# A change to a kernel

A Trainium2 kernel in raw Bass for eight cores. Each change is traced through the code before it is run; then its result is given, and at the end why.

## The inputs

From the reference program:

~~~python
D_MODEL = 1024
BATCH = 8
SEQ = 2048
DEPTH = 2
DEC_BATCH = 128
DEC_SEQ = 4
N_MIXERS = 2
GLA_HEADS = 4
GLA_DK = D_MODEL // 2
GLA_DV = D_MODEL
GLA_DK_HEAD = GLA_DK // GLA_HEADS
GLA_DV_HEAD = GLA_DV // GLA_HEADS
GLA_GATE_RANK = 16
GLA_TAU = 16.0
GLA_CHUNK = 64
GLA_IN = 2 * GLA_DK + 2 * GLA_DV + GLA_GATE_RANK
CONV_WIDTH = 3
D_FF = 4 * D_MODEL
N_GLA = (DEPTH + 1) // 2
N_CONV = DEPTH // 2
ALPHA = (2 * DEPTH) ** 0.25
BETA = (8 * DEPTH) ** -0.25
LN_EPS = 1e-5
RMS_EPS = 1e-6
def setup_inputs(seed: int = 0) -> dict:
    key = jax.random.key(seed)
    ks = jax.random.split(key, 20)
    nrm = jax.random.normal
    f32 = jnp.float32
    return {
        "x_prompt": nrm(ks[0], (BATCH, SEQ, D_MODEL), f32),
        "x_sample": nrm(ks[1], (DEC_BATCH, DEC_SEQ, D_MODEL), f32),
        "state_gla": 0.5 * nrm(ks[2], (N_GLA, DEC_BATCH, GLA_HEADS, GLA_DK_HEAD, GLA_DV_HEAD), f32),
        "state_conv": nrm(ks[3], (N_CONV, DEC_BATCH, CONV_WIDTH - 1, D_MODEL), f32),
        "gla_w_in": nrm(ks[4], (N_GLA, D_MODEL, GLA_IN), f32) * D_MODEL ** -0.5,
        "gla_w_gate_up": nrm(ks[5], (N_GLA, GLA_GATE_RANK, GLA_DK), f32) * GLA_GATE_RANK ** -0.5,
        "gla_b_gate": 0.1 * nrm(ks[6], (N_GLA, GLA_DK), f32),
        "gla_norm_g": 1.0 + 0.01 * nrm(ks[7], (N_GLA, GLA_HEADS, GLA_DV_HEAD), f32),
        "gla_w_o": nrm(ks[8], (N_GLA, GLA_DV, D_MODEL), f32) * (GLA_DV ** -0.5 * BETA),
        "conv_w_in": nrm(ks[9], (N_CONV, D_MODEL, 3 * D_MODEL), f32) * D_MODEL ** -0.5,
        "conv_w_conv": nrm(ks[10], (N_CONV, CONV_WIDTH, D_MODEL), f32) * CONV_WIDTH ** -0.5,
        "conv_w_out": nrm(ks[11], (N_CONV, D_MODEL, D_MODEL), f32) * (D_MODEL ** -0.5 * BETA),
        "mlp_w_up": nrm(ks[12], (DEPTH, D_MODEL, D_FF), f32) * D_MODEL ** -0.5,
        "mlp_w_down": nrm(ks[13], (DEPTH, D_FF, D_MODEL), f32) * (D_FF ** -0.5 * BETA),
        "ln1_g": 1.0 + 0.01 * nrm(ks[14], (DEPTH, D_MODEL), f32),
        "ln1_b": 0.01 * nrm(ks[15], (DEPTH, D_MODEL), f32),
        "ln2_g": 1.0 + 0.01 * nrm(ks[16], (DEPTH, D_MODEL), f32),
        "ln2_b": 0.01 * nrm(ks[17], (DEPTH, D_MODEL), f32),
    }
~~~

## The kernel

This version passes the check below. Parts that the changes do not touch are left out, as marked.

~~~python
import numpy as np
from contextlib import ExitStack
import concourse.bass as bass
import concourse.mybir as mybir
from concourse.bass_utils import run_bass_kernel_spmd
F32 = mybir.dt.float32
BF16 = mybir.dt.bfloat16
AF = mybir.ActivationFunctionType
ALU = mybir.AluOpType
D = 1024
NCH = 8
NT = 512
NS = 64
NSEQ = 16
SMP = 4
ALPHA = 4.0 ** 0.25
LN_EPS = 1e-5
RMS_EPS = 1e-6
QSCALE = 128.0 ** -0.5
TAU = 16.0
NSLOT = 4
P_NG, P_CW, P_LE, P_RE, P_BG, P_TOT = 64, 72, 96, 97, 98, 102
C_ID, C_CP, C_CS, C_SEQ, C_SCAN, C_TOT = 0, 128, 256, 320, 336, 848
class Sig:
    def __init__(self, nc, stack, name, values):
        self.sem = stack.enter_context(nc.semaphore(name))
        self.n = 0
        self.values = values.setdefault(name, {})
    def tick(self, *event, by=1):
        self.n += by
        self.values[event] = self.n
        return self.sem, by
    def got(self, *event):
        return self.sem, self.values.get(event, 1)
def mlp_stages(l):
    return [n + str(l) + str(q) for q in range(4) for n in ("up", "dn")]
SLABS = ["v", "qk", "r", "wo"] + mlp_stages(0) + ["cg", "h", "bg", "co"] + mlp_stages(1)
LN_OF = {"wo": 0, "dn03": 1, "co": 2, "dn13": 3}
def linear_order():
    out = []
    def plain(name):
        for t in range(4):
            out.extend((name, t, m) for m in range(NCH))
        out.append((name, SMP, 0))
# ... lines 45 to 54 left out
LIN = linear_order()
POS = {g: i for i, g in enumerate(LIN)}
LN_TILES = [(ln, t) for ln in range(4) for t in range(5)]
LN_NAME = {v: k for k, v in LN_OF.items()}
def ln_last(ln, t):
    return POS[LN_NAME[ln], t, 0 if t == SMP else NCH - 1]
def ln_due(i, lag):
    return [(ln, t) for ln, t in LN_TILES if ln_last(ln, t) + lag == i]
LIN_END = len(LIN) + 18
def emit(nc, values):
    din = lambda name, shape: nc.dram_tensor(name, list(shape), F32, kind="ExternalInput").ap()
    dout = lambda name, shape: nc.dram_tensor(name, list(shape), F32, kind="ExternalOutput").ap()
    xt = din("xt", (128, 16896))
    sg = din("sg", (NSEQ, 4, 128, 256))
    sct = din("sct", (128, 256))
    w_in0 = din("gla_w_in", (D, 3088))
# ... lines 71 to 86 left out
    RING, XB, XF, HH, LNR, CON = (base, base + 65536, base + 99328, base + 166912, base + 200704, base + 210944)
    def at(name, shape, dt, offset):
        return nc.alloc_sbuf_tensor_at(name, list(shape), dt, offset=offset)
# ... lines 90 to 93 left out
    def tile_of(buf, t):
        if t == SMP:
            return buf[:, 16384:16896].rearrange("p (c n) -> p c n", c=NCH)
        return buf[:, t * 4096:(t + 1) * 4096].rearrange("p (c n) -> p c n", c=NCH)
    xb = [tile_of(xb_all, t) for t in range(5)]
    xf = [tile_of(xf_all, t) for t in range(5)]
    hq = [tile_of(h_all, t) for t in range(5)]
    rst = [at("rst%d" % i, (128, 512), F32, LNR + 2048 * i) for i in range(2)]
    sqt = [at("sqt%d" % i, (128, 512), F32, LNR + 4096 + 2048 * i) for i in range(2)]
    zsq = [at("zsq%d" % i, (128, 512), BF16, LNR + 8192 + 1024 * i) for i in range(2)]
    prm = at("prm_s", (128, P_TOT), F32, CON)
    prx = at("prx", (128, 52), F32, CON + 416)
    ones_ln = at("ones_ln", (128, 128), BF16, CON + 640)
    ones_rms = at("ones_rms", (128, 128), BF16, CON + 896)
    idb = at("idb", (128, 128), BF16, CON + 1152)
    tails = [at("tails%d" % i, (128, NCH, 2), F32, CON + 1408 + 64 * i) for i in range(2)]
    rss = at("rss", (128, 64), F32, CON + 1536)
    vt = [at("vt0", (128, 4, 1024), BF16, XF + 49152), at("vt1", (128, 4, 1024), BF16, XF)]
    qd = [at("qd0", (128, 4, 512), BF16, XF + 57344), at("qd1", (128, 4, 512), BF16, XF + 8192)]
    kd = [at("kd0", (128, 4, 512), BF16, XF + 61440), at("kd1", (128, 4, 512), BF16, XF + 12288)]
    e1 = [at("e1_%d" % i, (128, 512), F32, XF + 16384 + 2048 * i) for i in range(2)]
    cb = [at("cb%d" % i, (128, 512), F32, XF + 20480 + 2048 * i) for i in range(2)]
    eb = [at("eb%d" % i, (128, 512), F32, XF + 24576 + 2048 * i) for i in range(2)]
# ... lines 117 to 119 left out
    W = at("W", (128, 4, 256), F32, XF + 36864)
# ... lines 121 to 153 left out
    def qm_diag(h):
        a = qm[:, :, h, 0:4]
        return bass.AP(a.tensor, a.offset, [list(a.ap[0]), [4 * NS + 4, NSEQ], [1, 4]])
# ... lines 157 to 165 left out
    pb = [stack.enter_context(nc.psum_tensor("pb%d" % i, [128, 512], F32)) for i in range(8)]
    pb_bf = [p[:, 0:256].bitcast(BF16) for p in pb]
    col = lambda i: prm[:, i:i + 1]
    ln_g = lambda ln, c: col(16 * ln + c)
    ln_b = lambda ln, c: col(16 * ln + 8 + c)
    ag = lambda ln, c: prx[:, 8 * ln + c:8 * ln + c + 1]
    ab = lambda ln, c: prx[:, 24 + 8 * ln + c:24 + 8 * ln + c + 1]
    nbg = lambda h: prx[:, 48 + h:49 + h]
    def per_chunk(first):
        return prm[:, first:first + NCH].unsqueeze(2).to_broadcast([128, NCH, NS])
    def per_chunk4(first):
        return prm[:, first:first + NCH].unsqueeze(2).unsqueeze(3).to_broadcast([128, NCH, NSEQ, 4])
    sig = lambda name: Sig(nc, stack, name, values)
    s_cst, s_glw, s_ms, s_prx, s_idb = sig("s_cst"), sig("s_glw"), sig("s_ms"), sig("s_prx"), sig("s_idb")
    s_xb = [sig("s_xb%d" % t) for t in range(5)]
    s_xf = [sig("s_xf%d" % t) for t in range(5)]
    s_ring = [sig("s_ring%d" % i) for i in range(NSLOT)]
    s_va = sig("s_va_half")
    s_glp, s_glT, s_gtp, s_e1, s_sp = sig("s_glp"), sig("s_glT"), sig("s_gtp"), sig("s_e1"), sig("s_sp")
    s_scan, s_cml, s_cen, s_eb, s_enb = sig("s_scan"), sig("s_cml"), sig("s_cen"), sig("s_eb"), sig("s_enb")
    s_carg, s_cn, s_elf, s_Wf, s_gpd = sig("s_carg"), sig("s_cn"), sig("s_elf"), sig("s_Wf"), sig("s_gpd")
# ... lines 187 to 196 left out
    s_sq, s_hq, s_z, s_zb, s_zsq = sig("s_sq"), sig("s_hq"), sig("s_z"), sig("s_zb"), sig("s_zsq")
    s_stat, s_msq, s_var, s_lnl, s_rstd = sig("s_stat"), sig("s_msq"), sig("s_var"), sig("s_lnl"), sig("s_rstd")
    s_d, s_n, s_lxb, s_y = sig("s_d"), sig("s_n"), sig("s_lxb"), sig("s_y")
# ... lines 200 to 212 left out
    def lin_bank(i):
        return i % 5
# ... lines 215 to 217 left out
    def pe_program():
        held = {}
        def claim(b):
            if b in held:
                pe.wait_ge(*held[b])
        def gl(t, b):
            n = NS if t == SMP else NT
            claim(b)
            for c in range(NCH):
                ins = pe.matmul(pb[b][0:16, 0:n], lhsT=glw[:, c, :], rhs=xb[t][:, c, :], start=(c == 0), stop=(c == NCH - 1))
            ins.then_inc(*s_glp.tick(t))
            held[b] = s_glT.got(t)
        def core(step):
            n, stage = divmod(step, 4)
            u, blk = divmod(n, 4)
            t0 = blk * 128
            if stage == 0 and n < 16:
                claim(3)
                for h in range(4):
                    ins = pe.matmul(pb[3][:, h * 128:(h + 1) * 128], lhsT=kd[u % 2][:, h, t0:t0 + 128],
                                    rhs=qd[u % 2][:, h, t0:t0 + 128], start=True, stop=True)
                ins.then_inc(*s_scp.tick(n))
                held[3] = s_sT.got(n)
                claim(4)
                for h in range(4):
                    ins = pe.transpose(out=pb_bf[4][:, h * 128:(h + 1) * 128], in_=kd[u % 2][:, h, t0:t0 + 128], identity=idb[:])
                ins.then_inc(*s_ktp.tick(n))
                held[4] = s_kT.got(n)
            if stage == 1 and 1 <= n <= 16:
                claim(3)
                pe.wait_ge(*s_osq.got(n - 1, 1))
                for vc in range(2):
                    ins = pe.matmul(pb[3][:, :], lhsT=ones_rms[:], rhs=osq[:, vc].rearrange("p h n -> p (h n)"), start=(vc == 0),
                                    stop=(vc == 1))
                ins.then_inc(*s_rmp.tick(n - 1))
                held[3] = s_rl.got(n - 1)
            if stage == 2 and n < 16:
                pe.wait_ge(*s_kT.got(n))
                for hb in range(2):
                    claim(4 + hb)
                    for h in (2 * hb, 2 * hb + 1):
                        ins = pe.matmul(pb[4 + hb][:, (h % 2) * 256:(h % 2 + 1) * 256], lhsT=kT[n % 2][:, h * 128:(h + 1) * 128],
                                        rhs=vt[u % 2][:, blk, h * 256:(h + 1) * 256], start=True, stop=True)
                    ins.then_inc(*s_kvp.tick(n, hb))
                    held[4 + hb] = s_W.got(n, 2 * hb + 1)
            if stage == 3 and n < 16:
                pe.wait_ge(*s_sT.got(n))
                if n:
                    pe.wait_ge(*s_Sbf.got(n, 3))
                for hb in range(2):
                    claim(6 + hb)
                    for c in range(4):
                        h, vc = 2 * hb + c // 2, c % 2
                        out = pb[6 + hb][:, c * 128:(c + 1) * 128]
                        ins = pe.matmul(out, lhsT=vt[u % 2][:, blk, h * 256 + vc * 128:h * 256 + (vc + 1) * 128],
                                        rhs=sT[n % 2][:, h, :], start=True, stop=(n == 0))
                        if n:
                            ins = pe.matmul(out, lhsT=Sbf[n % 2][:, h, vc * 128:(vc + 1) * 128],
                                            rhs=qd[u % 2][:, h, t0:t0 + 128], start=False, stop=True)
                    ins.then_inc(*s_op.tick(n, hb))
                    held[6 + hb] = s_on.got(n, hb)
        pe.wait_ge(*s_ms.got())
        pe.wait_ge(*s_cst.got())
        pe.wait_ge(*s_idb.got())
        pe.wait_ge(*s_glw.got())
        rot = 0
        for u in range(4):
            pe.wait_ge(*s_xb[u].got())
            for k in range(16):
                if k == 0:
                    gl(u, rot % 3)
                    rot += 1
# ... lines 290 to 311 left out
                if k < 4:
# ... lines 313 to 317 left out
                    pe.matmul(pb[b][:, :], lhsT=wg[:, k * 128:(k + 1) * 128], rhs=glT[:, :], start=True,
                              stop=True).then_inc(*s_gtp.tick(u, k))
                    held[b] = s_e1.got(u, k)
                if u == 3 and k == 4:
# ... lines 322 to 347 left out
        held[b] = s_qk.got(SMP)
# ... lines 349 to 419 left out
        pe.wait_ge(*s_osb.got(1))
        held[6] = held[7] = s_osb.got(1)
        for c in range(NCH):
            ins = pe.transpose(out=pb[7][:, c * NS:(c + 1) * NS], in_=os_[:, c * 128:(c + 1) * 128], identity=idf[:])
        ins.then_inc(*s_otp.tick())
        held[7] = s_on.got(SMP)
        kln = 0
        for i in range(LIN_END):
            if i < len(LIN):
                name, t, m = LIN[i]
                b = lin_bank(i)
                if t == 0 and m == 0:
                    pe.wait_ge(*landed(name))
# ... lines 433 to 444 left out
                else:
                    src = xb[t]
                    if name in ("up00", "up10", "cg") and m == 0:
                        pe.wait_ge(*s_lxb.got({"up00": 0, "cg": 1, "up10": 2}[name], t, 0 if t == SMP else 7))
                if t < 4:
                    for c in range(NCH):
# ... lines 451 to 475 left out
                held[4] = s_rl.got("s")
            for ln, t in LN_TILES:
                name = LN_NAME[ln]
                if t == SMP:
                    if POS[name, t, 0] + 2 != i:
                        continue
                    bm = 6 + kln % 2
                    claim(bm)
                    claim(5)
                    pe.wait_ge(*s_zb.got(ln, t, 0))
                    pe.wait_ge(*s_zsq.got(ln, t, 0))
                    z2 = zsq[0][:, :].rearrange("p (c n) -> p c n", c=NCH)
                    for c in range(NCH):
                        pe.matmul(pb[bm][:, 0:NS], lhsT=ones_ln[:], rhs=xb[t][:, c, :], start=(c == 0), stop=(c == NCH - 1))
                    for c in range(NCH):
                        ins = pe.matmul(pb[5][:, 0:NS], lhsT=ones_ln[:], rhs=z2[:, c, :], start=(c == 0), stop=(c == NCH - 1))
                    ins.then_inc(*s_stat.tick(ln, t, 7))
                else:
                    c = i - 2 - POS[name, t, 0]
                    if not 0 <= c < NCH:
                        continue
                    bm = 6 + kln % 2
                    if c == 0:
                        claim(bm)
                        claim(5)
                    pe.wait_ge(*s_zb.got(ln, t, c))
                    pe.matmul(pb[bm][:, :], lhsT=ones_ln[:], rhs=xb[t][:, c, :], start=(c == 0), stop=(c == NCH - 1))
                    pe.wait_ge(*s_zsq.got(ln, t, c))
                    pe.matmul(pb[5][:, :], lhsT=ones_ln[:], rhs=zsq[c % 2][:, :], start=(c == 0),
                              stop=(c == NCH - 1)).then_inc(*s_stat.tick(ln, t, c))
                    if c < NCH - 1:
                        continue
                held[5] = s_var.got(ln, t)
                held[bm] = s_d.got(ln, t, 7)
                kln += 1
    def mean_bank(ln, t):
        return pb[6 + (5 * ln + t) % 2]
    def act_program():
        def core(step):
            n, stage = divmod(step, 4)
            u, blk = divmod(n, 4)
            if stage == 0 and n < 16:
                if n >= 2:
                    act.wait_ge(*s_kvp.got(n - 2, 1))
                act.wait_ge(*s_ktp.got(n))
                act.activation(out=kT[n % 2][:, :], in_=pb_bf[4], func=AF.Copy).then_inc(*s_kT.tick(n))
                if n:
                    if n >= 2:
                        act.wait_ge(*s_op.got(n - 2, 1))
                    act.wait_ge(*s_cn.got(u))
                    for h in range(4):
                        act.wait_ge(*s_W.got(n - 1, h))
                        act.activation(out=Sbf[n % 2][:, h, :], in_=W[:, h, :], func=AF.Identity,
                                       scale=cn[u % 2][:, h, blk:blk + 1]).then_inc(*s_Sbf.tick(n, h))
            if stage == 1 and 1 <= n <= 16:
                if n >= 2:
                    act.wait_ge(*s_on.got(n - 2, 1))
                act.wait_ge(*s_rmp.got(n - 1))
                act.activation(out=rsd[:, :, :].rearrange("p h n -> p (h n)"), in_=pb[3][:, :], func=AF.Ln,
                               bias=col(P_RE)).then_inc(*s_rl.tick(n - 1))
                act.wait_ge(*s_rl.got(n - 1))
                act.activation(out=rsd[:, :, :], in_=rsd[:, :, :], func=AF.Exp, scale=-0.5).then_inc(*s_rsd.tick(n - 1))
            if stage == 3 and n < 16:
                if n:
                    act.wait_ge(*s_rmp.got(n - 1))
                for hb in range(2):
                    act.wait_ge(*s_op.got(n, hb))
                    act.activation(out=osq[:, :, 2 * hb:2 * hb + 2, :].rearrange("p v h n -> p h v n"),
                                   in_=pb[6 + hb][:, :].rearrange("p (h v n) -> p h v n", h=2, v=2),
                                   func=AF.Square).then_inc(*s_osq.tick(n, hb))
        act.wait_ge(*s_cst.got())
        act.wait_ge(*s_prx.got())
        rot = 0
        bank = {}
# ... lines 550 to 630 left out
        act.activation(out=osqs[:, :, :, :].rearrange("p v h n -> p h v n"),
                       in_=pb[7][:, :].rearrange("p (h v n) -> p h v n", h=4, v=2), func=AF.Square).then_inc(*s_osq.tick(SMP))
        for i in range(LIN_END):
            if i == 1:
                act.wait_ge(*s_rmp.got("s"))
                act.activation(out=rsds[:, :, :].rearrange("p h n -> p (h n)"), in_=pb[4][:, 0:256], func=AF.Ln,
                               bias=col(P_RE)).then_inc(*s_rl.tick("s"))
                act.wait_ge(*s_rl.got("s"))
                act.activation(out=rsds[:, :, :], in_=rsds[:, :, :], func=AF.Exp, scale=-0.5).then_inc(*s_rsd.tick("s"))
            for ln, t in ln_due(i, 3):
                r = rss if t == SMP else rst[(5 * ln + t) % 2]
                nn = NS if t == SMP else NT
                if t == SMP and ln:
                    act.wait_ge(*s_n.got(ln - 1, SMP, 0))
                elif t < SMP and 5 * ln + t >= 2:
                    pl, pt = divmod(5 * ln + t - 2, 5)
                    if pt == SMP:
                        pl, pt = divmod(5 * ln + t - 4, 5)
                    act.wait_ge(*s_n.got(pl, pt, 7))
                act.wait_ge(*s_stat.got(ln, t, 7))
                act.activation(out=r[:, 0:nn], in_=mean_bank(ln, t)[:, 0:nn], func=AF.Square).then_inc(*s_msq.tick(ln, t))
                act.wait_ge(*s_var.got(ln, t))
                act.activation(out=r[:, 0:nn], in_=r[:, 0:nn], func=AF.Ln, bias=col(P_LE)).then_inc(*s_lnl.tick(ln, t))
                act.wait_ge(*s_lnl.got(ln, t))
                act.activation(out=r[:, 0:nn], in_=r[:, 0:nn], func=AF.Exp, scale=-0.5).then_inc(*s_rstd.tick(ln, t))
            for ln, t in LN_TILES:
                if t == SMP:
                    if ln_last(ln, t) + 6 == i and ln < 3:
                        act.wait_ge(*s_n.got(ln, t, 3))
                        act.activation(out=xb[t], in_=xf[t], func=AF.Copy).then_inc(*s_lxb.tick(ln, t, 0))
                    continue
                c = i - 6 - ln_last(ln, t)
                if not 0 <= c < NCH:
                    continue
                act.wait_ge(*s_n.got(ln, t, c))
                if ln < 3:
                    act.activation(out=xb[t][:, c, :], in_=xf[t][:, c, :], func=AF.Identity, scale=ln_g(ln, c),
                                   bias=ln_b(ln, c)).then_inc(*s_lxb.tick(ln, t, c))
                else:
                    act.activation(out=xf[t][:, c, :], in_=xf[t][:, c, :], func=AF.Identity, scale=ln_g(ln, c),
                                   bias=ln_b(ln, c)).then_inc(*s_y.tick(t, c))
            if i >= len(LIN):
                continue
            name, t, m = LIN[i]
            b = lin_bank(i)
            if name[:2] == "up":
                j = s_sq.n
                act.wait_ge(*s_lp.got(name, t, m))
                if j >= 2:
                    act.wait_ge(s_hq.sem, j - 1)
                act.activation(out=sqt[j % 2][:, :], in_=pb[b][:, :], func=AF.Square).then_inc(*s_sq.tick(name, t, m))
            elif name in LN_OF:
                ln = LN_OF[name]
                act.wait_ge(*s_z.got(name, t, m))
                if t == SMP:
                    act.wait_ge(*s_stat.got(ln, 3, 6))
                    act.activation(out=zsq[0][:, :].rearrange("p (c n) -> p c n", c=NCH), in_=xf[t],
                                   func=AF.Square).then_inc(*s_zsq.tick(ln, t, 0))
                else:
                    if m >= 2:
# ... lines 691 to 697 left out
                    else:
                        ins = act.activation(out=zsq[m % 2][:, :], in_=xf[t][:, m, :], func=AF.Square)
                    ins.then_inc(*s_zsq.tick(ln, t, m))
            elif name == "cg":
                j = s_cg.n
# ... lines 703 to 708 left out
            elif name == "h" and t < SMP:
# ... lines 710 to 713 left out
                act.activation(out=ca[t // 3][m % 2][:, :], in_=cu[t // 3][m % 2][:, 2:2 + NT], func=AF.Identity,
                               scale=col(P_CW + 16 + m)).then_inc(*s_a2.tick(t, m))
    def dve_program():
        def core(step):
            n, stage = divmod(step, 4)
            u, blk = divmod(n, 4)
            if stage == 0 and n < 16:
                if n >= 2:
                    dve.wait_ge(*s_op.got(n - 2, 1))
                dve.wait_ge(*s_scp.got(n))
                dve.tensor_tensor(out=sT[n % 2][:, :, :], in0=pb[3][:, :].rearrange("p (h j) -> p h j", h=4),
                                  in1=caus[:, :].unsqueeze(1).to_broadcast([128, 4, 128]), op=ALU.mult).then_inc(*s_sT.tick(n))
            if stage == 1 and 1 <= n <= 16:
                pu, pblk = divmod(n - 1, 4)
                dve.wait_ge(*s_rsd.got(n - 1))
                for hb in range(2):
                    out = hq[pu][:, 4 * hb:4 * hb + 4, pblk * 128:(pblk + 1) * 128].rearrange("p (h v) n -> p h v n", h=2)
                    dve.tensor_tensor(out=out, in0=pb[6 + hb][:, :].rearrange("p (h v n) -> p h v n", h=2, v=2),
                                      in1=rsd[:, 2 * hb:2 * hb + 2, :].unsqueeze(2).to_broadcast([128, 2, 2, 128]),
                                      op=ALU.mult).then_inc(*s_on.tick(n - 1, hb))
            if stage == 2 and n < 16:
                dve.wait_ge(*s_cn.got(u))
                for h in range(4):
                    if n:
                        dve.wait_ge(*s_Sbf.got(n, h))
                    dve.wait_ge(*s_kvp.got(n, h // 2))
                    dve.scalar_tensor_tensor(out=W[:, h, :], in0=W[:, h, :], scalar=cn[u % 2][:, h, blk:blk + 1],
                                             in1=pb[4 + h // 2][:, (h % 2) * 256:(h % 2 + 1) * 256], op0=ALU.mult,
                                             op1=ALU.add).then_inc(*s_W.tick(n, h))
        dve.memset(ones_ln[:], 1.0 / 1024.0)
        dve.memset(ones_rms[:], 1.0 / 256.0)
        dve.memset(W[:], 0.0)
        dve.memset(dlt[:], 0.0)
        dve.memset(tails[0][:], 0.0).then_inc(*s_ms.tick())
        dve.wait_ge(*s_cst.got())
        dve.wait_ge(*s_ms.got())
        for ln in range(3):
            dve.tensor_scalar(out=prx[:, 8 * ln:8 * ln + 8], in0=prm[:, 16 * ln:16 * ln + 8], scalar1=ALPHA, scalar2=None, op0=ALU.mult)
            dve.tensor_scalar(out=prx[:, 24 + 8 * ln:32 + 8 * ln], in0=prm[:, 16 * ln + 8:16 * ln + 16], scalar1=ALPHA, scalar2=None,
                              op0=ALU.mult)
        dve.tensor_scalar(out=prx[:, 48:52], in0=prm[:, P_BG:P_BG + 4], scalar1=-1.0, scalar2=None, op0=ALU.mult).then_inc(*s_prx.tick())
        dve.tensor_copy(out=scanm[:], in_=scf[:])
        dve.tensor_copy(out=idb[:], in_=xbid[:]).then_inc(*s_idb.tick())
        dve.wait_ge(*s_idb.got())
        rot = 0
        for u in range(4):
            for k in range(16):
                if k == 0:
                    rot += 1
                b, rot = rot % 3, rot + 1
                if k < 4:
# ... lines 765 to 843 left out
        for g in range(33):
# ... lines 845 to 864 left out
            for s in seq_at.get(g, ()):
                sb = s0buf(s)
                dve.wait_ge(*s_qsp.got(s))
                for h in range(4):
                    dve.wait_ge(*s_ksp.got(s, h // 2))
                    dve.scalar_tensor_tensor(out=S0[sb][:, h, :], in0=S0[sb][:, h, :], scalar=els[:, h, s:s + 1],
                                             in1=pb[4 + h // 2][:, (h % 2) * 256:(h % 2 + 1) * 256], op0=ALU.mult,
                                             op1=ALU.add).then_inc(*s_Sn.tick(s, h))
        dve.wait_ge(*s_qsp.got(NSEQ - 1))
        for hb in range(2):
            dve.tensor_copy(out=os_[:, hb * 512:(hb + 1) * 512], in_=pb[6 + hb][0:NS, :]).then_inc(*s_osb.tick(hb))
        for i in range(LIN_END):
# ... lines 877 to 886 left out
                dve.wait_ge(*s_on.got(SMP))
                dve.tensor_tensor(out=hq[SMP], in0=hq[SMP], in1=sl, op=ALU.mult).then_inc(*s_og.tick(SMP, 0))
            for ln, t in ln_due(i, 3):
                r = rss if t == SMP else rst[(5 * ln + t) % 2]
                nn = NS if t == SMP else NT
                dve.wait_ge(*s_msq.got(ln, t))
                dve.tensor_tensor(out=r[:, 0:nn], in0=pb[5][:, 0:nn], in1=r[:, 0:nn], op=ALU.subtract).then_inc(*s_var.tick(ln, t))
            for ln, t in LN_TILES:
                mb = mean_bank(ln, t)
                if t == SMP:
                    if ln_last(ln, t) + 4 == i:
                        mbc = mb[:, 0:NS].unsqueeze(1).to_broadcast([128, NCH, NS])
                        dve.wait_ge(*s_z.got(LN_NAME[ln], t, 0))
                        dve.wait_ge(*s_zb.got(ln, t, 0))
                        dve.wait_ge(*s_zsq.got(ln, t, 0))
                        dve.tensor_tensor(out=xf[t], in0=xf[t], in1=mbc, op=ALU.subtract).then_inc(*s_d.tick(ln, t, 7))
                        dve.wait_ge(*s_d.got(ln, t, 7))
                        dve.wait_ge(*s_rstd.got(ln, t))
                        dve.tensor_tensor(out=xf[t], in0=xf[t], in1=rss[:, :].unsqueeze(1).to_broadcast([128, NCH, NS]),
                                          op=ALU.mult).then_inc(*s_n.tick(ln, t, 0))
                        dve.wait_ge(*s_n.got(ln, t, 0))
                        dve.tensor_tensor(out=xf[t], in0=xf[t], in1=per_chunk(16 * ln), op=ALU.mult).then_inc(*s_n.tick(ln, t, 2))
                        dve.wait_ge(*s_n.got(ln, t, 2))
                        dve.tensor_tensor(out=xf[t], in0=xf[t], in1=per_chunk(16 * ln + 8), op=ALU.add).then_inc(*s_n.tick(ln, t, 3))
                    continue
                c = i - 4 - ln_last(ln, t)
                if 0 <= c < NCH:
                    if c == 0:
                        dve.wait_ge(*s_stat.got(ln, t, 7))
                    dve.wait_ge(*s_z.got(LN_NAME[ln], t, c))
                    dve.wait_ge(*s_zb.got(ln, t, c))
                    dve.wait_ge(*s_zsq.got(ln, t, c))
                    if ln:
                        ins = dve.scalar_tensor_tensor(out=xf[t][:, c, :], in0=xf[t][:, c, :], scalar=ab(ln - 1, c), in1=mb[:, :],
                                                       op0=ALU.add, op1=ALU.subtract)
                    else:
                        ins = dve.tensor_tensor(out=xf[t][:, c, :], in0=xf[t][:, c, :], in1=mb[:, :], op=ALU.subtract)
                    ins.then_inc(*s_d.tick(ln, t, c))
                if 1 <= c <= NCH:
                    r = rst[(5 * ln + t) % 2]
                    if c == 1:
                        dve.wait_ge(*s_rstd.got(ln, t))
                    dve.wait_ge(*s_d.got(ln, t, c - 1))
                    dve.tensor_tensor(out=xf[t][:, c - 1, :], in0=xf[t][:, c - 1, :], in1=r[:, :], op=ALU.mult).then_inc(*s_n.tick(ln, t, c - 1))
            if i >= len(LIN):
                continue
            name, t, m = LIN[i]
            b = lin_bank(i)
            ps = pb[b][:, :]
            if name[:2] == "up":
# ... lines 937 to 947 left out
            elif name == "wo" or name == "co" or name[:2] == "dn":
# ... lines 949 to 956 left out
                if prev is not None:
                    dve.wait_ge(*(s_lxb.got(prev, t, 0) if t == SMP else s_lxb.got(prev, t, m)))
                if not first:
                    dve.wait_ge(*s_z.got(name[:3] + str(int(name[3]) - 1), t, m))
# ... lines 961 to 1016 left out
    def pool_program():
        def load(name):
            pool.dma_start(out=wts(name), in_=slab_src[name].rearrange("(k p) n -> p k n", p=128)).then_inc(
                *s_ring[slot[name]].tick(name, by=16))
        def load_x(t):
            lo, hi = (t * 4096, (t + 1) * 4096) if t < SMP else (16384, 16896)
            pool.dma_start(out=xb_all[:, lo:hi], in_=xt[:, lo:hi]).then_inc(*s_xb[t].tick(by=16))
# ... lines 1024 to 1056 left out
        for i in range(LIN_END):
# ... lines 1058 to 1075 left out
                continue
            name, t, m = LIN[i]
            if name in LN_OF:
                ln = LN_OF[name]
                pool.wait_ge(*s_z.got(name, t, m))
                if t == SMP:
                    ins = pool.tensor_copy(out=xb[t], in_=xf[t])
                elif ln:
                    ins = pool.tensor_scalar(out=xb[t][:, m, :], in0=xf[t][:, m, :], scalar1=ab(ln - 1, m), scalar2=None, op0=ALU.add)
                else:
                    ins = pool.tensor_copy(out=xb[t][:, m, :], in_=xf[t][:, m, :])
                ins.then_inc(*s_zb.tick(ln, t, m))
            elif name == "cg" and t < SMP:
                k = t * NCH + m
                if k < 2:
                    pool.wait_ge(*s_lp.got("dn03", 3, 7))
                    pool.wait_ge(*s_lp.got("dn03", SMP, 0))
                else:
# ... lines 1094 to 1096 left out
                if t:
                    pool.wait_ge(*s_tl.got(t - 1, m))
                pool.tensor_copy(out=cu[t // 3][m % 2][:, 0:2], in_=tails[t % 2][:, m, :]).then_inc(*s_hal.tick(t, m))
            elif name == "h" and t < SMP:
                pool.wait_ge(*s_u.got(t, m))
                if t:
                    pool.wait_ge(*s_hal.got(t - 1, m))
                pool.tensor_copy(out=tails[(t + 1) % 2][:, m, :], in_=cu[t // 3][m % 2][:, NT:NT + 2]).then_inc(*s_tl.tick(t, m))
            elif name == "cg":
                pool.wait_ge(*s_scin.got())
# ... lines 1107 to 1112 left out
        def load_s0(s):
            b = s0buf(s)
            sp.dma_start(out=S0[b][:, :, :], in_=sg[s].rearrange("h d v -> d h v")).then_inc(*s_S0[b].tick(s, by=16))
        def load_x(t):
            lo, hi = (t * 4096, (t + 1) * 4096) if t < SMP else (16384, 16896)
            sp.dma_start(out=xf_all[:, lo:hi], in_=xt[:, lo:hi]).then_inc(*s_xf[t].tick(by=16))
# ... lines 1119 to 1179 left out
def build_program():
    values = {}
    emit(bass.Bass("TRN2", target_bir_lowering=False), values)
    nc = bass.Bass("TRN2", target_bir_lowering=False)
    emit(nc, values)
    return nc
def _consts():
    cst = np.zeros((128, C_TOT), np.float32)
    cst[:, C_ID:C_ID + 128] = np.eye(128, dtype=np.float32)
    s = np.arange(128)[:, None]
    t = np.arange(128)[None, :]
    cst[:, C_CP:C_CP + 128] = np.where(s <= t, 1.0, 0.0)
    same4 = (s // 4) == (t // 4)
    cst[:, C_CS:C_CS + 64] = np.where(same4 & (s <= t), 1.0, 0.0)[:, 0:64]
    cst[:, C_SEQ:C_SEQ + 16] = np.where((s // 4) == np.arange(16)[None, :], 1.0, 0.0)
    cst[:, C_SCAN:C_SCAN + 512] = np.where(np.arange(512) % 128 == 0, 0.0, 1.0)[None, :]
    return cst
def _fm(v):
    return np.ascontiguousarray(np.asarray(v, np.float32).reshape(-1, 128).T)
def _pack(prompt, sample):
    p = prompt.reshape(4, NT, NCH, 128).transpose(3, 0, 2, 1).reshape(128, -1)
    s = sample.reshape(NS, NCH, 128).transpose(2, 1, 0).reshape(128, -1)
    return np.ascontiguousarray(np.concatenate([p, s], 1))
_NC_CACHE = {}
# ... lines 1204 to 1250 left out
~~~

## The check

Each version is built for the chip and then run in the instruction-level simulator with its race detector on. The run must end, and the outputs must be finite and agree with the reference within bounds. A version can fail by a data race, a semaphore race, a deadlock, NaN or inf, wrong values, a read of memory that it has not written, or a refusal by the build. The simulator fills memory that was never written with NaN and refuses most reads of bytes that still belong to an earlier tile.

## Change 1, to the kernel above

~~~diff
--- before.py
+++ after.py
@@ -61,6 +61,8 @@
 def ln_due(i, lag):
     return [(ln, t) for ln, t in LN_TILES if ln_last(ln, t) + lag == i]
 LIN_END = len(LIN) + 18
+def lag_of(ln, c):
+    return 4 + (c if ln == 3 else 5 * c // 4)
 def emit(nc, values):
     din = lambda name, shape: nc.dram_tensor(name, list(shape), F32, kind="ExternalInput").ap()
     dout = lambda name, shape: nc.dram_tensor(name, list(shape), F32, kind="ExternalOutput").ap()
@@ -102,12 +104,15 @@
     sqt = [at("sqt%d" % i, (128, 512), F32, LNR + 4096 + 2048 * i) for i in range(2)]
     zsq = [at("zsq%d" % i, (128, 512), BF16, LNR + 8192 + 1024 * i) for i in range(2)]
     prm = at("prm_s", (128, P_TOT), F32, CON)
-    prx = at("prx", (128, 52), F32, CON + 416)
-    ones_ln = at("ones_ln", (128, 128), BF16, CON + 640)
-    ones_rms = at("ones_rms", (128, 128), BF16, CON + 896)
-    idb = at("idb", (128, 128), BF16, CON + 1152)
-    tails = [at("tails%d" % i, (128, NCH, 2), F32, CON + 1408 + 64 * i) for i in range(2)]
-    rss = at("rss", (128, 64), F32, CON + 1536)
+    prx = at("prx", (128, 79), F32, CON + 416)
+    ones_ln = at("ones_ln", (128, 128), BF16, CON + 736)
+    ones_rms = at("ones_rms", (128, 128), BF16, CON + 992)
+    idb = at("idb", (128, 128), BF16, CON + 1248)
+    tails = [at("tails%d" % i, (128, NCH, 2), F32, CON + 1504 + 64 * i) for i in range(2)]
+    rss = at("rss", (128, 64), F32, CON + 1632)
+    zacc = [at("zacc%d" % t, (128, 512), F32, XB + 8192 * t) for t in range(4)]
+    onesf = at("onesf", (128, 128), F32, XF + 45056 + 512)
+    absum = at("absum", (128, 3), F32, XF + 45056 + 1024)
     vt = [at("vt0", (128, 4, 1024), BF16, XF + 49152), at("vt1", (128, 4, 1024), BF16, XF)]
     qd = [at("qd0", (128, 4, 512), BF16, XF + 57344), at("qd1", (128, 4, 512), BF16, XF + 8192)]
     kd = [at("kd0", (128, 4, 512), BF16, XF + 61440), at("kd1", (128, 4, 512), BF16, XF + 12288)]
@@ -171,12 +176,15 @@
     ag = lambda ln, c: prx[:, 8 * ln + c:8 * ln + c + 1]
     ab = lambda ln, c: prx[:, 24 + 8 * ln + c:24 + 8 * ln + c + 1]
     nbg = lambda h: prx[:, 48 + h:49 + h]
+    abc = lambda ln, c: prx[:, 52 + 8 * ln + c:53 + 8 * ln + c]
+    mab = lambda ln: prx[:, 76 + ln:77 + ln]
     def per_chunk(first):
         return prm[:, first:first + NCH].unsqueeze(2).to_broadcast([128, NCH, NS])
     def per_chunk4(first):
         return prm[:, first:first + NCH].unsqueeze(2).unsqueeze(3).to_broadcast([128, NCH, NSEQ, 4])
     sig = lambda name: Sig(nc, stack, name, values)
     s_cst, s_glw, s_ms, s_prx, s_idb = sig("s_cst"), sig("s_glw"), sig("s_ms"), sig("s_prx"), sig("s_idb")
+    s_abs, s_mabp, s_abc = sig("s_abs"), sig("s_mabp"), sig("s_abc")
     s_xb = [sig("s_xb%d" % t) for t in range(5)]
     s_xf = [sig("s_xf%d" % t) for t in range(5)]
     s_ring = [sig("s_ring%d" % i) for i in range(NSLOT)]
@@ -280,6 +288,9 @@
         pe.wait_ge(*s_cst.got())
         pe.wait_ge(*s_idb.got())
         pe.wait_ge(*s_glw.got())
+        pe.wait_ge(*s_abs.got(2))
+        pe.matmul(pb[7][:, 0:3], lhsT=onesf[:], rhs=absum[:], start=True, stop=True).then_inc(*s_mabp.tick())
+        held[7] = s_abc.got()
         rot = 0
         for u in range(4):
             pe.wait_ge(*s_xb[u].got())
@@ -496,10 +507,11 @@
                         continue
                     bm = 6 + kln % 2
                     if c == 0:
+                        claim(5)
+                    if c == NCH - 1:
                         claim(bm)
-                        claim(5)
-                    pe.wait_ge(*s_zb.got(ln, t, c))
-                    pe.matmul(pb[bm][:, :], lhsT=ones_ln[:], rhs=xb[t][:, c, :], start=(c == 0), stop=(c == NCH - 1))
+                        pe.wait_ge(*s_zb.got(ln, t, c))
+                        pe.matmul(pb[bm][:, :], lhsT=ones_ln[:], rhs=xb[t][:, 2, :], start=True, stop=True)
                     pe.wait_ge(*s_zsq.got(ln, t, c))
                     pe.matmul(pb[5][:, :], lhsT=ones_ln[:], rhs=zsq[c % 2][:, :], start=(c == 0),
                               stop=(c == NCH - 1)).then_inc(*s_stat.tick(ln, t, c))
@@ -648,7 +660,11 @@
                         pl, pt = divmod(5 * ln + t - 4, 5)
                     act.wait_ge(*s_n.got(pl, pt, 7))
                 act.wait_ge(*s_stat.got(ln, t, 7))
-                act.activation(out=r[:, 0:nn], in_=mean_bank(ln, t)[:, 0:nn], func=AF.Square).then_inc(*s_msq.tick(ln, t))
+                if ln and t < SMP:
+                    ins = act.activation(out=r[:, 0:nn], in_=mean_bank(ln, t)[:, 0:nn], func=AF.Square, bias=mab(ln - 1))
+                else:
+                    ins = act.activation(out=r[:, 0:nn], in_=mean_bank(ln, t)[:, 0:nn], func=AF.Square)
+                ins.then_inc(*s_msq.tick(ln, t))
                 act.wait_ge(*s_var.got(ln, t))
                 act.activation(out=r[:, 0:nn], in_=r[:, 0:nn], func=AF.Ln, bias=col(P_LE)).then_inc(*s_lnl.tick(ln, t))
                 act.wait_ge(*s_lnl.got(ln, t))
@@ -659,16 +675,14 @@
                         act.wait_ge(*s_n.got(ln, t, 3))
                         act.activation(out=xb[t], in_=xf[t], func=AF.Copy).then_inc(*s_lxb.tick(ln, t, 0))
                     continue
-                c = i - 6 - ln_last(ln, t)
-                if not 0 <= c < NCH:
-                    continue
-                act.wait_ge(*s_n.got(ln, t, c))
-                if ln < 3:
-                    act.activation(out=xb[t][:, c, :], in_=xf[t][:, c, :], func=AF.Identity, scale=ln_g(ln, c),
-                                   bias=ln_b(ln, c)).then_inc(*s_lxb.tick(ln, t, c))
-                else:
-                    act.activation(out=xf[t][:, c, :], in_=xf[t][:, c, :], func=AF.Identity, scale=ln_g(ln, c),
-                                   bias=ln_b(ln, c)).then_inc(*s_y.tick(t, c))
+                for c in [c for c in range(NCH) if ln_last(ln, t) + lag_of(ln, c) + 2 == i]:
+                    act.wait_ge(*s_n.got(ln, t, c))
+                    if ln < 3:
+                        act.activation(out=xb[t][:, c, :], in_=xf[t][:, c, :], func=AF.Identity, scale=ln_g(ln, c),
+                                       bias=ln_b(ln, c)).then_inc(*s_lxb.tick(ln, t, c))
+                    else:
+                        act.activation(out=xf[t][:, c, :], in_=xf[t][:, c, :], func=AF.Identity, scale=ln_g(ln, c),
+                                       bias=ln_b(ln, c)).then_inc(*s_y.tick(t, c))
             if i >= len(LIN):
                 continue
             name, t, m = LIN[i]
@@ -742,6 +756,7 @@
                                              op1=ALU.add).then_inc(*s_W.tick(n, h))
         dve.memset(ones_ln[:], 1.0 / 1024.0)
         dve.memset(ones_rms[:], 1.0 / 256.0)
+        dve.memset(onesf[:], 1.0 / 1024.0)
         dve.memset(W[:], 0.0)
         dve.memset(dlt[:], 0.0)
         dve.memset(tails[0][:], 0.0).then_inc(*s_ms.tick())
@@ -752,9 +767,19 @@
             dve.tensor_scalar(out=prx[:, 24 + 8 * ln:32 + 8 * ln], in0=prm[:, 16 * ln + 8:16 * ln + 16], scalar1=ALPHA, scalar2=None,
                               op0=ALU.mult)
         dve.tensor_scalar(out=prx[:, 48:52], in0=prm[:, P_BG:P_BG + 4], scalar1=-1.0, scalar2=None, op0=ALU.mult).then_inc(*s_prx.tick())
+        dve.wait_ge(*s_prx.got())
+        for ln in range(3):
+            dve.tensor_reduce(out=absum[:, ln:ln + 1], in_=prx[:, 24 + 8 * ln:32 + 8 * ln], axis=mybir.AxisListType.X,
+                              op=ALU.add).then_inc(*s_abs.tick(ln))
         dve.tensor_copy(out=scanm[:], in_=scf[:])
         dve.tensor_copy(out=idb[:], in_=xbid[:]).then_inc(*s_idb.tick())
         dve.wait_ge(*s_idb.got())
+        dve.wait_ge(*s_mabp.got())
+        for ln in range(3):
+            dve.tensor_scalar(out=prx[:, 52 + 8 * ln:60 + 8 * ln], in0=prx[:, 24 + 8 * ln:32 + 8 * ln], scalar1=pb[7][:, ln:ln + 1],
+                              scalar2=None, op0=ALU.subtract)
+        dve.tensor_copy(out=prx[:, 76:79], in_=pb[7][:, 0:3]).then_inc(*s_abc.tick())
+        dve.wait_ge(*s_abc.got())
         rot = 0
         for u in range(4):
             for k in range(16):
@@ -909,25 +934,22 @@
                         dve.wait_ge(*s_n.got(ln, t, 2))
                         dve.tensor_tensor(out=xf[t], in0=xf[t], in1=per_chunk(16 * ln + 8), op=ALU.add).then_inc(*s_n.tick(ln, t, 3))
                     continue
-                c = i - 4 - ln_last(ln, t)
-                if 0 <= c < NCH:
+                for c in [c for c in range(NCH) if ln_last(ln, t) + lag_of(ln, c) == i]:
                     if c == 0:
                         dve.wait_ge(*s_stat.got(ln, t, 7))
                     dve.wait_ge(*s_z.got(LN_NAME[ln], t, c))
-                    dve.wait_ge(*s_zb.got(ln, t, c))
-                    dve.wait_ge(*s_zsq.got(ln, t, c))
                     if ln:
-                        ins = dve.scalar_tensor_tensor(out=xf[t][:, c, :], in0=xf[t][:, c, :], scalar=ab(ln - 1, c), in1=mb[:, :],
+                        ins = dve.scalar_tensor_tensor(out=xf[t][:, c, :], in0=xf[t][:, c, :], scalar=abc(ln - 1, c), in1=mb[:, :],
                                                        op0=ALU.add, op1=ALU.subtract)
                     else:
                         ins = dve.tensor_tensor(out=xf[t][:, c, :], in0=xf[t][:, c, :], in1=mb[:, :], op=ALU.subtract)
                     ins.then_inc(*s_d.tick(ln, t, c))
-                if 1 <= c <= NCH:
-                    r = rst[(5 * ln + t) % 2]
-                    if c == 1:
+                for c in [c for c in range(NCH) if ln_last(ln, t) + lag_of(ln, c) + 1 == i]:
+                    if c == 0:
                         dve.wait_ge(*s_rstd.got(ln, t))
-                    dve.wait_ge(*s_d.got(ln, t, c - 1))
-                    dve.tensor_tensor(out=xf[t][:, c - 1, :], in0=xf[t][:, c - 1, :], in1=r[:, :], op=ALU.mult).then_inc(*s_n.tick(ln, t, c - 1))
+                    dve.wait_ge(*s_d.got(ln, t, c))
+                    dve.tensor_tensor(out=xf[t][:, c, :], in0=xf[t][:, c, :], in1=rst[(5 * ln + t) % 2][:, :],
+                                      op=ALU.mult).then_inc(*s_n.tick(ln, t, c))
             if i >= len(LIN):
                 continue
             name, t, m = LIN[i]
@@ -1079,12 +1101,13 @@
                 ln = LN_OF[name]
                 pool.wait_ge(*s_z.got(name, t, m))
                 if t == SMP:
-                    ins = pool.tensor_copy(out=xb[t], in_=xf[t])
-                elif ln:
-                    ins = pool.tensor_scalar(out=xb[t][:, m, :], in0=xf[t][:, m, :], scalar1=ab(ln - 1, m), scalar2=None, op0=ALU.add)
-                else:
-                    ins = pool.tensor_copy(out=xb[t][:, m, :], in_=xf[t][:, m, :])
-                ins.then_inc(*s_zb.tick(ln, t, m))
+                    pool.tensor_copy(out=xb[t], in_=xf[t]).then_inc(*s_zb.tick(ln, t, m))
+                elif m:
+                    if m > 1:
+                        pool.wait_ge(*s_zb.got(ln, t, m - 1))
+                    pool.tensor_tensor(out=xb[t][:, 2, :] if m == NCH - 1 else zacc[t][:, :],
+                                       in0=xf[t][:, 0, :] if m == 1 else zacc[t][:, :], in1=xf[t][:, m, :],
+                                       op=ALU.add).then_inc(*s_zb.tick(ln, t, m))
             elif name == "cg" and t < SMP:
                 k = t * NCH + m
                 if k < 2:
~~~

### Trace

1. The hunks in order.
 - `lag_of(ln, c)`: 4 + c for ln 3, otherwise 4 + 5c//4.
 - Constants: `prx` grows to 79 columns and its neighbours shift. `zacc`, `onesf` and `absum` are new, placed over XB and XF bytes.
 - New accessors `abc` and `mab`; new semaphores `s_abs`, `s_mabp`, `s_abc`.
 - PE preamble: a matmul into `pb[7][:, 0:3]`.
 - PE statistics: one mean matmul at c = 7 on `xb[t][:, 2, :]`; `claim(bm)` moves to c = 7.
 - ACT: `Square` takes a bias for ln > 0 and t < 4; the xb/y writes follow `lag_of + 2`.
 - DVE preamble: a memset, three reduces, three subtracts, one copy.
 - DVE LN loop: subtract at `lag_of`, multiply at `lag_of + 1`; the waits on `s_zb` and `s_zsq` go.
 - Pool: a running sum into `zacc` and then `xb[t][:, 2, :]`; no `s_zb` tick at m = 0.

2. Space. `prx` runs from 416 to 416 + 316 = 732, below 736. `ones_ln` ends at 992, `ones_rms` at 1248, `idb` at 1504, the two tails at 1632, and `rss` at 1888. CON is base + 210944, so the end is base + 212832, within the usable space of about 208 KiB. `onesf` occupies XF+45568 to 46080 and `absum` 46080 to 46092. `W` ends at XF+40960 and `vt0` starts at 49152. What else lies in between is in left-out lines.

3. Preamble order. Does PE read `onesf` and `absum` after they are written? The memset precedes the tick of `s_ms`, which PE awaits; `pe.wait_ge(*s_abs.got(2))` covers the reduces, and those follow `dve.wait_ge(*s_prx.got())`. DVE ticks `s_idb` before it waits on `s_mabp`, so PE can get past its `s_idb` wait. DVE reads pb[7] only after `s_mabp`, and takes one PSUM operand per instruction. fp32 operands pair with fp32. `held[7] = s_abc.got()` guards reuse. No cycle here.

4. Arithmetic. With ln > 0 and t < 4, xf lacks the deferred `ab`. The mean of z + ab is mean(xf) + mab, where mab sums 1024 features times 1/1024. `Square` with bias mab gives the full mean squared. The subtract adds ab - mab and removes mean(xf), which is right. The `zsq` bias lines are left out. The sample tile keeps its own formula.

5. Pool sum. `zacc[t]` covers 2048 bytes at XB + 8192t, which is chunks 0 and 1 of xb[t]. At m = 1 it adds xf chunks 0 and 1, both `s_z` waits having been passed. m = 2..6 wait on `s_zb` of m - 1, and m = 7 writes chunk 2 in bf16. PE waits on `s_zb(7)`. Do the removed DVE waits leave the xf write unordered? At c = 0 DVE waits on `s_stat(ln, t, 7)`, issued after PE waited on `s_zsq` for every c and on `s_zb(7)`. Pool's and ACT's reads are therefore finished. ACT's writes of xb chunks 0 to 2 follow `s_n`, hence `s_stat(7)` too. Closed.

6. Now the schedule. `5 * c // 4` for c = 0..7 gives 0, 1, 2, 3, 5, 6, 7, 8. So for ln < 3 the subtract of c = 7 falls at ln_last + 12, where it was ln_last + 11. Who waits on it? `held[bm] = s_d.got(ln, t, 7)`, met at the next claim of that bank. Banks alternate with kln, so tile 2 and the sample tile share one: for ln 0, kln 2 and kln 4 both give bank 6.

7. Positions in a `plain` group: tiles 0..3 of eight, then `(name, SMP, 0)`. Let L be ln_last(0, 2). Then ln_last(0, 3) = L + 8 and POS of the sample tile is L + 9. Lines 45 to 54 of `linear_order` are left out, so it is not printed that "wo" is added by `plain`. The printed `plain` is the general form, and the old lag of 11 fits it without a spare step.

8. PE for the sample tile: `if POS[name, t, 0] + 2 != i: continue` passes at i = L + 11. There `claim(bm)` waits on `s_d(0, 2, 7)`. PE issues in order, so until that wait is met it does not reach the sample statistics or `s_stat.tick(0, SMP, 7)`.

9. DVE at i = L + 12. It first runs `for ln, t in ln_due(i, 3)`: ln_last of the sample tile is L + 9, plus 3 equals L + 12, so (0, SMP) is due. It executes `dve.wait_ge(*s_msq.got(ln, t))` for the sample tile. The subtract of tile 2, c = 7, is also due at L + 12, but in the `for ln, t in LN_TILES` loop that comes after in the same iteration. DVE waits in program order.

10. ACT produces that `s_msq` in its own L + 12 iteration, after `act.wait_ge(*s_stat.got(ln, t, 7))` for the sample tile. PE is still at the claim. The ring is: PE waits on DVE's `s_d(0, 2, 7)`, DVE waits on ACT's `s_msq(0, SMP)`, ACT waits on PE's `s_stat(0, SMP, 7)`. No engine can leave it.

11. Could semaphore counts let one pass early? `s_d` is counted in DVE order: before L + 12, tile 2 has ticked c = 0..6, with c = 6 at L + 11. Tile 3's first subtract is at L + 8 + 4 = L + 12, after tile 2 in the loop, so none of its ticks exists yet. The value needed is the one from c = 7 itself; the count stays one short.

12. Before the change: c = 7 was subtracted at L + 11, an iteration before DVE met the `s_msq` wait, so the ring was open. At ln 3 `lag_of` is still 4 + c and stays open. The other tile pairs meet the claim at ln_last + 18, well after + 12. Only the sample tile, with its single-position group, closes the ring.

13. Weighing: data ordering, arithmetic and space close on the printed lines, and unseen aliases around XF+45056 remain a lesser doubt. The ring of steps 8 to 10 does not depend on timing, only on "wo" (or dn03 or co) being laid out as `plain` prints. The forecast is a hang at the first sample-tile layer norm.

Verdict before the run: it deadlocks (chance of passing: 8 in 100).

### Result

The version deadlocked.

~~~text
DeadlockException: Deadlock detected!
simulate(): machine quiescent with 5 timeline(s) still parked — deadlock:
  Core 0: PE waits for DVE, DVE waits for ACT, ACT waits for PE.
  Core 0: PE is stuck at I-2614 (EventSemaphore, just after kernel.py:462): s_d (Sem196) is 23 and must be >= 24. DVE I-13594 (TensorTensor, kernel.py:945) would add 1, but comes 3 instructions after I-13591, where DVE is stuck; 108 more instructions would add to it.
  Core 0: DVE is stuck at I-13591 (EventSemaphore, just before kernel.py:918): s_msq (Sem192) is 4 and must be >= 5. ACT I-10922 (Activation, kernel.py:666) would add 1, but comes 1 instruction after I-10921, where ACT is stuck; 15 more instructions would add to it.
  Core 0: ACT is stuck at I-10921 (EventSemaphore, just before kernel.py:666): s_stat (Sem191) is 32 and must be >= 33. PE I-2633 (Matmult, kernel.py:502) would add 1, but comes 19 instructions after I-2614, where PE is stuck; 99 more instructions would add to it.
  Core 0: SP is stuck at I-16732 (EventSemaphore, just before kernel.py:1176): s_lp (Sem185) is 35 and must be >= 296. PE I-2642 (Matmult, kernel.py:462) would add 1, but comes 28 instructions after I-2614, where PE is stuck; 657 more instructions would add to it.
  Core 0: PL is stuck at I-16182 (EventSemaphore, just before kernel.py:1041): s_lp (Sem185) is 35 and must be >= 66. PE I-2642 (Matmult, kernel.py:462) would add 1, but comes 28 instructions after I-2614, where PE is stuck; 657 more instructions would add to it.
~~~

## Trying a fix

Steps 8 to 10 found it. s_d at 23 of 24 lacks the subtract of (0, 2, 7); s_msq at 4 of 5 and s_stat at 32 of 33 lack the entries of (0, SMP). The sample branch at ln_last + 11 needs that subtract by then, so the lag of chunk 7 must be 11 again.

~~~diff
--- before.py
+++ after.py
@@ -63,5 +63,5 @@
 LIN_END = len(LIN) + 18
 def lag_of(ln, c):
-    return 4 + (c if ln == 3 else 5 * c // 4)
+    return 4 + (c if ln == 3 else min(5 * c // 4, NCH - 1))
 def emit(nc, values):
     din = lambda name, shape: nc.dram_tensor(name, list(shape), F32, kind="ExternalInput").ap()
~~~

The lags become 4, 5, 6, 7, 9, 10, 11, 11, so s_d(ln, 2, 7) is issued before DVE meets s_msq of the sample tile, for ln 0, 1 and 2. Chunks 6 and 7 share an iteration but keep their order and counts, and the ACT lag ends at 13 as in the passing kernel. No space changes. A later fault in the bias arithmetic, or a race in left-out lines, may still appear; that doubt is moderate. Chance of passing: 84 in 100.

The patched version passed the check.

The pass confirms that the ring is gone and that it hid no second fault the check finds; the patched version was not run on a chip. The patch cures it and gives up only chunk 7's extra iteration; chunks 4 to 6 stay later. "must be 11 again" is too strong: on the printed lines DVE could also run the `LN_TILES` loop before the `ln_due(i, 3)` loop, though that version was not run. The try's claim for ln 1 and 2 rests on the left-out lines that lay out dn03 and co; for these only the pass speaks.

## Why change 1 failed

Each engine passes its waits in program order, so a tick placed behind a wait cannot help to meet that wait. The code itself gives the rule. In the passing kernel the last subtract of tile 2 stood one iteration before DVE's wait for the sample tile, and that protected the same claim. A chip would very likely hang as well; the Trainium skill's hang page names unsatisfiable semaphore waits as a cause.

The trace in hindsight. The forecast of a hang was right, and steps 8 to 11 decided it. Step 12 is too wide: "The other tile pairs meet the claim at ln_last + 18" holds for tiles 0 and 2, and 1 and 3, of one layer norm. Tile 3 pairs with tile 0 of the next, the sample tile with tile 1 of the next, at distances that rest partly on left-out lines. Step 7 assumed that "wo" is laid out by `plain`; the counts in the message agree with that. The doubt about aliases near XF+45056 is settled as far as the check goes: the patched version keeps `onesf` and `absum` there and passed.

To carry over. When a schedule lag is stretched, list every wait on a delayed tick, bank claims included, and check whether the producing engine now meets, between the tick's old place and its new one, a wait that depends on the waiting engine; groups with a single position come round soonest.
